# A change to a kernel

A Trainium2 kernel in Tile for eight cores. Each change is traced through the code before it is run; then its result is given, and at the end why.

## The inputs

From the reference program:

~~~python
D_MODEL = 1024
BATCH = 1
SEQ = 1024
DEPTH = 1
GRID_W = 64
CTX_LEN = 256
RET_HEADS = 4
RET_DK = D_MODEL // RET_HEADS
RET_DV = 2 * RET_DK
RET_CHUNK = 128
DIFF_DH = 64
DIFF_HEADS = D_MODEL // (2 * DIFF_DH)
DIFF_BLOCK = 128
D_FF = ((8 * D_MODEL // 3 + 127) // 128) * 128
CONV_W = 3
ROPE_BASE = 10000.0
LN_EPS = 1e-5
RET_Q = RET_HEADS * RET_DK
RET_V = RET_HEADS * RET_DV
DIFF_QK = DIFF_HEADS * 2 * DIFF_DH
DIFF_V = DIFF_HEADS * 2 * DIFF_DH
IN_SIZES = (RET_Q, RET_Q, RET_V, RET_V, DIFF_QK, DIFF_QK, DIFF_V, D_MODEL, D_MODEL)
N_IN = 2 * RET_Q + 2 * RET_V + 2 * DIFF_QK + DIFF_V + 2 * D_MODEL
kernel_name = 'hybrid_retention_diffattn_dit_layer'
_drawn_inputs = setup_float32
def setup_float32(seed: int = 0) -> dict:
    key = jax.random.key(0)
    ks = jax.random.split(key, 24)
    L, D = DEPTH, D_MODEL
    beta = (8.0 * DEPTH) ** -0.25
    def nrm(k, shape, scale):
        return scale * jax.random.normal(k, shape, jnp.float32)
    gamma0 = 1.0 - 2.0 ** (-5.0 - np.arange(RET_HEADS, dtype=np.float32))
    logit0 = jnp.asarray(np.log(gamma0 / (1.0 - gamma0)), jnp.float32)
    return {
        'x': nrm(ks[0], (BATCH, SEQ, D), 1.0),
        'c': nrm(ks[1], (BATCH, D), 1.0),
        'ctx': nrm(ks[2], (BATCH, CTX_LEN, D), 1.0),
        'c_ctx': nrm(ks[3], (D,), 1.0),
        'ln_in_g': 1.0 + nrm(ks[4], (D,), 0.02),
        'ln_in_b': nrm(ks[5], (D,), 0.02),
        'w_mod': nrm(ks[6], (L, D, 6 * D), 0.5 * D ** -0.5),
        'b_mod': nrm(ks[7], (L, 6 * D), 0.02),
        'w_in': nrm(ks[8], (L, D, N_IN), D ** -0.5),
        'b_gate': nrm(ks[9], (L, 2 * D), 0.02),
        'ret_decay_logit': logit0 + nrm(ks[10], (L, 2, RET_HEADS), 0.1),
        'diff_lambda': nrm(ks[11], (L, 4, DIFF_DH), 0.1),
        'diff_subln_g': 1.0 + nrm(ks[12], (L, 2 * DIFF_DH), 0.02),
        'w_ret_out': nrm(ks[13], (L, RET_V, D), RET_V ** -0.5),
        'w_diff_out': nrm(ks[14], (L, DIFF_V, D), DIFF_V ** -0.5),
        'w_o': nrm(ks[15], (L, D, D), beta * D ** -0.5),
        'ln1_g': 1.0 + nrm(ks[16], (L, D), 0.02),
        'ln1_b': nrm(ks[17], (L, D), 0.02),
        'w_up': nrm(ks[18], (L, D, 2 * D_FF), D ** -0.5),
        'conv_w': nrm(ks[19], (L, CONV_W, D_FF), CONV_W ** -0.5),
        'conv_b': nrm(ks[20], (L, D_FF), 0.02),
        'w_down': nrm(ks[21], (L, D_FF, D), beta * D_FF ** -0.5),
        'ln2_g': 1.0 + nrm(ks[22], (L, D), 0.02),
        'ln2_b': nrm(ks[23], (L, D), 0.02),
    }
def setup_float32(seed=0):
    import zlib
    import numpy as np
    out = dict(_drawn_inputs(seed))
    spreads = {}
    factors = {'ctx': 4.415,
     'c_ctx': 3.025,
     'ln_in_g': 2.85,
     'b_mod': 4.496,
     'b_gate': 49.618,
     'ret_decay_logit': 26.12,
     'diff_lambda': 8.0,
     'diff_subln_g': 64.0,
     'ln1_g': 7.673,
     'ln1_b': 7.745,
     'conv_b': 24.853,
     'ln2_g': 7.934,
     'ln2_b': 8.21,
     'ln_in_b': 5.235}
    for name, (base, spread) in spreads.items():
        noise = np.random.default_rng([zlib.crc32(name.encode()), seed]).standard_normal(out[name].shape)
        drawn = base * np.exp(spread * noise) if base else spread * noise
        out[name] = jnp.asarray(drawn.astype(out[name].dtype))
    for name, factor in factors.items():
        out[name] = (out[name] * factor).astype(out[name].dtype)
    return out
def setup_inputs():
    return {k: jnp.asarray(v).astype(jnp.bfloat16) for k, v in setup_float32(0).items()}
~~~

## The kernel

This version passes the check below. Parts that the changes do not touch are left out, as marked.

~~~python
import numpy as np
import ml_dtypes
from contextlib import ExitStack
import concourse.bass as bass
from concourse.libnrt import get_dma_mask_from_physical, logical_to_physical_core_id
from concourse.replica_groups import CoreAddress
from concourse import mybir
BF = mybir.dt.bfloat16
F32 = mybir.dt.float32
F32R = mybir.dt.float32r
F16 = mybir.dt.float16
AF = mybir.ActivationFunctionType
OP = mybir.AluOpType
AX = mybir.AxisListType.X
EPS = 1e-5
ALPHA = 2.0 ** 0.25
GROUP = [list(range(8))]
OFF_QR, OFF_KR, OFF_VR, OFF_GR = 0, 1024, 2048, 4096
OFF_QD, OFF_KD, OFF_VD, OFF_GATE = 6144, 7168, 8192, 9216
NFF = 22
NW = 8
NW2 = 8
C_COSR, C_SINR = 0, 1024
C_WV = 2048
C_QF, C_QB = 2052, 2308
C_DP, C_DN = 2564, 3076
C_END = 3588
def input_shard_spec():
    m = ("core_a", "core_b", "hbm")
    return {"x": (None, m, None), "ctx": (None, m, None)}
def _axial(head_dim):
    half = head_dim // 2
    inv = (10000.0 ** (-(np.arange(0, half, 2, dtype=np.float32) / half))).astype(np.float32)
    row = np.repeat(np.arange(16, dtype=np.float32), 64)
    col = np.tile(np.arange(64, dtype=np.float32), 16)
    return np.concatenate([row[:, None] * inv, col[:, None] * inv], axis=-1)
# ... lines 37 to 52 left out
def _table_d():
    ad = np.tile(_axial(64).T, (4, 1))
    return np.concatenate([np.cos(ad), np.sin(ad)], axis=1).astype(np.float16)
def _table_i():
    t = np.zeros((128, 256), np.float32)
    t[:, 0:128] = np.eye(128)
    for p in range(128):
        if p % 64 < 32:
            t[p + 32, 128 + p] = -1.0
        else:
            t[p - 32, 128 + p] = 1.0
    return t
def _route(arm, r):
    me = logical_to_physical_core_id(arm.logical, arm.node_id_4)
    to = logical_to_physical_core_id(arm.logical - arm.logical % 8 + r, arm.node_id_4)
    a = CoreAddress.from_physical(to)
    return a.pnc, a.rid, get_dma_mask_from_physical(me, to)
def kernel(tc, ins, outs):
    nc = tc.nc
    out = outs[0]
    V, S, G, T, SP = nc.vector, nc.scalar, nc.gpsimd, nc.tensor, nc.sync
# ... lines 74 to 87 left out
    with ExitStack() as es:
# ... lines 89 to 91 left out
        def B(name, dt=F32):
            return pp.tile([128, 512 if dt == F32 else 1024], dt, name=name, tag="B", bufs=8)
        def W(name, dt=BF):
            return wp.tile([128, 4096 if dt in (BF, F16) else 2048], dt, name=name, tag="W")
        def const(shape, dt, name):
            return cp.tile(shape, dt, name=name)
        def kv(ap, k=8):
            return ap.rearrange("p (k n) -> p k n", k=k)
        def rows(ap):
            return ap.rearrange("(n f) -> n f", f=128)
        def sync(a, b):
            tc.add_manual_dep(a.ins, b.ins.name, mybir.DependencyInfo(mybir.DependencyClass.Sync, mybir.DependencyReason.DATA), reason="pace")
        def after(a, b):
            tc.add_manual_dep(a.ins, b.ins.name, mybir.DependencyInfo(mybir.DependencyClass.NoSync, mybir.DependencyReason.DATA), reason="order")
        chain, gate = [], []
        def ld(o_, i_, depth=2):
            d = SP.dma_start(out=o_, in_=i_)
            if len(chain) >= depth:
                sync(d, chain[-depth])
            elif gate:
                sync(d, gate[0])
            chain.append(d)
            return d
# ... lines 115 to 117 left out
        tp = sEarly.enter_context(tc.sbuf_pool(name="tmp", bufs=2))
        def at(shape, dt, name):
            return ap_.tile(shape, dt, name=name)
        def et(shape, dt, name):
            return ep.tile(shape, dt, name=name)
# ... lines 123 to 126 left out
        identf = ep.tile([128, 256], F32, name="identf", tag="pt", bufs=10)
        SP.dma_start(out=identf[:], in_=tab_i[:, :])
        vecA = const([16, 128], BF, "vecA")
        S.dma_start(out=vecA[0:8, :], in_=rows(ins["c"][0]))
        S.dma_start(out=vecA[8:16, :], in_=rows(ins["c_ctx"][:]))
        lg = const([128, 2], BF, "lg")
        S.dma_start(out=lg[:], in_=ins["ret_decay_logit"][0][:, bass.ds(hd, 1)].rearrange("a b -> b a").partition_broadcast(128).rearrange("p b a -> p (b a)"))
# ... lines 134 to 141 left out
        for nm, ap, n in [("lig", ins["ln_in_g"][:], 8),
                          ("lib", ins["ln_in_b"][:], 8), ("bmod", ins["b_mod"][0], 48),
                          ("l1g", ins["ln1_g"][0], 8), ("l1b", ins["ln1_b"][0], 8)]:
# ... lines 145 to 148 left out
        ident = const([128, 128], BF, "ident")
# ... lines 150 to 157 left out
        HK = [(0, 3), (3, 6), (6, 8)]
# ... lines 159 to 164 left out
        G.memset(mhalf[:], -0.5)
        def rsqrt(dst, src, n, scale=None, np_=128):
            tmp = const([128, n], F32, "rs_" + dst.name)
            if scale is None:
                V.tensor_scalar(out=tmp[0:np_, :], in0=src, scalar1=EPS, scalar2=None, op0=OP.add)
            else:
                V.tensor_scalar(out=tmp[0:np_, :], in0=src, scalar1=scale, scalar2=EPS, op0=OP.mult, op1=OP.add)
            return G.tensor_tensor(out=dst[0:np_, :], in0=tmp[0:np_, :], in1=mhalf[0:np_, 0:n], op=OP.pow)
        mv = const([128, 2, 2], F32, "mv")
        xrow = const([128, 1024], F16, "xrow")
        crow = ep.tile([32, 1024], F16, name="crow", tag="pt", bufs=10)
        def ln_stats(a, src, np_):
            st = const([128, 2, 6], F32, "st%d" % a)
            bn = [V.bn_stats(st[0:np_, i, :], src[:, i * 512:(i + 1) * 512]) for i in range(2)]
            aggr = V.bn_aggr(mv[0:np_, a, :], st[0:np_].rearrange("p a b -> p (a b)"))
            rs = const([128, 1], F32, "rs0_%d" % a)
            return bn, aggr, rsqrt(rs, mv[0:np_, a, 1:2], 1, np_=np_), rs
# ... lines 182 to 190 left out
        ps = B("colps", BF)
# ... lines 192 to 196 left out
        V.tensor_scalar(out=ch[:], in0=colA[:], scalar1=0.5, scalar2=None, op0=OP.mult)
# ... lines 198 to 202 left out
        V.tensor_tensor(out=cond[:, :, 2:4].rearrange("p k s -> p s k"), in0=condf[:].rearrange("p (s k) -> p s k", s=2),
                        in1=cond[:, :, 0:2].rearrange("p k s -> p s k"), op=OP.subtract)
# ... lines 205 to 215 left out
        ps = B("modps")
# ... lines 217 to 224 left out
        V.tensor_scalar(out=crow[:], in0=cown, scalar1=mv[0:32, 1, 0:1], scalar2=rsc[0:32, :], op0=OP.subtract, op1=OP.mult)
        ps = B("psc", F16)
# ... lines 227 to 237 left out
        V.tensor_scalar(out=la[:], in0=lgf[:], scalar1=-1.0, scalar2=None, op0=OP.mult)
        V.tensor_tensor(out=lb_[:], in0=lgf[:], in1=la[:], op=OP.min)
        after(S.activation(le[:], lb_[:], AF.Exp), xca)
        S.activation(ll[:], le[:], AF.Ln, bias=1.0)
        V.tensor_scalar(out=lm[:], in0=lgf[:], scalar1=0.0, scalar2=None, op0=OP.min)
        V.tensor_tensor(out=ld_[:], in0=lm[:], in1=ll[:], op=OP.subtract)
        col1 = const([128, 80], F32, "col1")
        ps = B("colps", BF)
        T.transpose(ps[:, 0:80], vec1[:], ident[0:80, 0:80])
        V.tensor_copy(col1[:], ps[:, 0:80])
        def c1(nm):
            return col1[:, pos1[nm][0]:pos1[nm][1]]
        hT = at([128, 8, 1024], BF, "hT")
        hcT = at([128, 8, 256], BF, "hcT")
        qaug = [et([128, 1024], BF, "qaug%d" % c) for c in range(2)]
        kaug = [et([128, 1280], BF, "kaug%d" % c) for c in range(2)]
        bm = c1("bmod")
        GB = const([128, 2, 2, 8], F32, "GB")
        mdone = []
        cc0 = tc.collective(replica_groups=GROUP, shared_outs=[mod1r[:], hct] + hxt, sems=5)
        with cc0 as cc:
            incs = []
# ... lines 260 to 263 left out
            incc = cc.remote_dma_broadcast_einops(hct, cT16[:].rearrange("p k t -> p (k t)"), remote_sem=cc.sems[4], repeat="R p f -> S p R f")
            cc.wait_inc(cc.sems[3], incm, acquire=[mod1r[:]])
            m1 = mod1r[:].rearrange("p r (b s) -> p s (r b)", s=2)
            for s in range(2):
# ... lines 268 to 275 left out
            for i, (a, b) in enumerate(HK):
                cc.wait_inc(cc.sems[i], incs[i], acquire=[hxt[i]])
                hv = hxt[i].rearrange("p r (k t) -> p r k t", t=128)
                for k in range(a, b):
                    mdone.append(V.tensor_scalar(out=hT[:, k, :].rearrange("p (r t) -> p r t", r=8), in0=hv[:, :, k - a, :], scalar1=GB[:, 0, 0, k:k + 1], scalar2=GB[:, 0, 1, k:k + 1], op0=OP.mult, op1=OP.add))
            cc.wait_inc(cc.sems[4], incc, acquire=[hct])
            hv = hct.rearrange("p r (k t) -> p r k t", t=32)
            for k in range(8):
# ... lines 284 to 298 left out
        for nm, ap, n in [("bg", ins["b_gate"][0], 16), ("cb", ins["conv_b"][0], 22),
                          ("cw0", ins["conv_w"][0][0], 22), ("cw1", ins["conv_w"][0][1], 22),
                          ("cw2", ins["conv_w"][0][2], 22), ("sub", ins["diff_subln_g"][0], 1)]:
# ... lines 302 to 308 left out
        ld(wrv, w_in[:, :, bass.ds(par * (OFF_KR - OFF_QR) + hd * 256 + OFF_QR, 256)])
        ld(tabc, tab_r[:, 0:2048])
        tabr = ep.tile([128, 1024], BF, name="tabr", tag="pt", bufs=10)
        tabm = ep.tile([128, 1024], BF, name="tabm", tag="pt", bufs=10)
        SP.dma_start(out=tabr[:, 0:516], in_=tab_r[:, C_WV:C_DP])
        SP.dma_start(out=tabm[:], in_=tab_r[:, C_DP:C_END])
        wgate = []
        for i in range(3):
            w = W("wgate%d" % i)
            ld(kv(w[:]), w_in[:, :, OFF_GATE + i * 512:OFF_GATE + (i + 1) * 512])
            wgate.append(kv(w[:]))
        wm2 = W("wm2")
        wm2v = kv(wm2[:])
# ... lines 322 to 325 left out
        def hx(k, h):
            return hT[:, k, h * 512:(h + 1) * 512]
        def hc(k):
            return hcT[:, k, :]
        def htok(k, tt):
            return hT[:, k, tt * 128:(tt + 1) * 128] if tt < 8 else hcT[:, k, (tt - 8) * 128:(tt - 7) * 128]
        late = []
        vaug = et([128, 10, 129], BF, "vaug")
        late.append(G.memset(qaug[0][64:128, :], 0.0))
        late.append(G.memset(kaug[0][64:128, :], 0.0))
        late.append(G.memset(kaug[0][64:65, :], 1.0))
        late.append(G.memset(qaug[1][0:64, :], 0.0))
        late.append(G.memset(kaug[1][0:64, :], 0.0))
        late.append(G.memset(kaug[1][0:1, :], 1.0))
        late.append(G.memset(vaug[:, :, 128:129], 1.0))
        vr = at([128, 10, 256], BF, "vr")
        QK = at([128, 2, 2, 1280], BF, "QK")
# ... lines 343 to 348 left out
        oA = at([128, 8, 128], BF, "oA")
        yA = at([128, 8, 256], BF, "yA")
        ysA = at([128, 8, 6], F32, "ysA")
        ysT_ = const([128, 8, 6], F32, "ystR")
        sgA = at([128, 8, 256], BF, "sgA")
        oR = const([128, 8, 128], BF, "oR")
        wdif, wret, wo = [], [], []
        for lst, src, n, nm in [(wdif, w_dif, 2, "wdif"), (wret, w_ret, 4, "wret")]:
            for i in range(n):
                w = W("%s%d" % (nm, i))
                ld(w[:].rearrange("p (k n) -> p k n", k=4), src[:, i * 4:(i + 1) * 4, :])
                lst.append(w)
        ysR = W("ysR")
        V.memset(ysR[:, 0:1], 0.0)
        yR = ysR[:, 0:2048].rearrange("p (r f) -> p r f", r=8)
        sgR = ysR[:, 2048:4096].rearrange("p (r f) -> p r f", r=8)
# ... lines 365 to 367 left out
        def qk_mm(i, k):
            which, h = grp[i]
            T.matmul(qkps[i][:], wqkd[:, k, which * 128:(which + 1) * 128], hx(k, h), start=(k == 0), stop=(k == 7))
        rlast_ = []
        def rope_mul(i):
            which, h = grp[i]
            ab = []
            for o in range(2):
                t = tp.tile([128, 512], F32R, name="ropeab", tag="rf", bufs=4)
                V.tensor_tensor(out=t[:], in0=qkps[i][:], in1=tabd[:, o * 1024 + h * 512:o * 1024 + h * 512 + 512], op=OP.mult)
                ab.append(t)
            return ab
        def rope_dif(i, ab):
            which, h = grp[i]
            dstt = (qaug, kaug)[which]
            sl = slice(h * 512, h * 512 + 512)
            ps2 = B("rotps")
            T.matmul(ps2[:], identr[:], ab[0][:], start=True, stop=False)
            T.matmul(ps2[:], rotf[:], ab[1][:], start=False, stop=True)
            for c in range(2):
                pr = slice(c * 64, c * 64 + 64)
                rlast_.append(S.copy(dstt[c][pr, sl], ps2[pr, :]))
# ... lines 390 to 392 left out
        prev = None
# ... lines 394 to 406 left out
        def pull(t):
            while queue and t > 0:
                c, f = queue.pop(0)
                f()
                t -= c
        def u_v(tt):
            ps = B("vps")
            for k in range(8):
                T.matmul(ps[:, 0:384], htok(k, tt), wvv[:, k, :], start=(k == 0), stop=(k == 7))
            S.copy(vaug[:, tt, 0:128], ps[:, 0:128])
            S.copy(vr[:, tt, :], ps[:, 128:384])
        tg = const([128, 16, 128], BF, "tg")
        bgh = const([128, 16], F32, "bgh")
        def u_tg(ct):
            ps = B("gtps")
            wv_ = wgate[ct // 4]
            for k in range(8):
                T.matmul(ps[:, 0:128], wv_[:, k, (ct % 4) * 128:(ct % 4 + 1) * 128], hown[:, k, :], start=(k == 0), stop=(k == 7))
            S.activation(tg[:, ct, :], ps[:, 0:128], AF.Tanh, scale=0.5, bias=bgh[:, ct:ct + 1])
        def u_gr(tt):
            ps = B("gps")
            for k in range(8):
                T.matmul(ps[:, 0:256], htok(k, tt), wgv[:, k, :], start=(k == 0), stop=(k == 7))
            th = tp.tile([128, 256], BF, name="th")
            S.activation(th[:], ps[:, 0:256], AF.Tanh, scale=0.5)
            V.scalar_tensor_tensor(out=sgA[:, tt, :], in0=th[:], scalar=1.0, in1=ps[:, 0:256], op0=OP.add, op1=OP.mult)
        rraw = {}
        def own(j, sl):
            return QK[:, bass.ds(par, 1), j, sl].rearrange("p a f -> p (a f)")
        def u_qr(h, j):
# ... lines 437 to 440 left out
            raw = tp.tile([128, 512], BF, name="rraw%d" % j, tag="rt", bufs=5)
            V.tensor_scalar(out=raw[:], in0=ps[:], scalar1=0.25, scalar2=None, op0=OP.mult)
            rraw[j] = raw
            if j == 1:
                cos = tabc[:, C_COSR + h * 512:C_COSR + h * 512 + 512]
                sin = tabc[:, C_SINR + h * 512:C_SINR + h * 512 + 512]
                for j in range(2):
                    e = V if j == 0 else G
                    t1 = tp.tile([128, 512], BF, name="rt1%d" % j, tag="rt", bufs=5)
                    t2 = tp.tile([128, 512], BF, name="rt2%d" % j, tag="rt", bufs=5)
# ... lines 451 to 453 left out
        def u_kc(j):
            ps = B("kcps2")
            for k in range(8):
                T.matmul(ps[:, 0:256], wrv[:, k, j * 128:(j + 1) * 128], hc(k), start=(k == 0), stop=(k == 7))
            S.activation(own(j, slice(1024, 1280)), ps[:, 0:256], AF.Copy, scale=0.25)
        def swap_qk():
            with tc.collective(replica_groups=GROUP, shared_outs=[QK[:]], sems=1, stream="qk") as cc:
                for arm in tc.SwitchCoreId([mybir.EngineType.Pool], n=128):
                    rank = arm.logical % 8
                    pnc, rid, mask = _route(arm, rank ^ 1)
                    half = QK[:, rank % 2]
                    cc.remote_dma(half, half, remote_sem=cc.sems[0], pid=pnc, routing_id=rid, dma_engine_mask=mask)
                    cc.wait_inc(cc.sems[0], bin(mask).count("1"), acquire=[QK[:]])
        knat = at([128, 10, 256], BF, "knat")
        def u_kn(tt):
            ps = B("knps", BF)
            for j in range(2):
                T.transpose(ps[:, j * 128:(j + 1) * 128], kT[:, j, tt * 128:(tt + 1) * 128], ident[:])
            V.tensor_copy(knat[:, tt, :], ps[:, 0:256])
# ... lines 473 to 479 left out
        col2 = const([128, 105], F32, "col2")
        def c2(nm):
            return col2[:, pos2[nm][0]:pos2[nm][1]]
        lq = const([128, 2, 64], F32, "lq")
# ... lines 484 to 491 left out
        def small_params():
            ps = B("colps", BF)
            T.transpose(ps[:, 0:105], vec2[:], ident[0:105, 0:105])
            V.tensor_copy(col2[:], ps[:, 0:105])
            V.tensor_scalar(out=bgh[:], in0=c2("bg"), scalar1=0.5, scalar2=None, op0=OP.mult)
            after(V.tensor_tensor(out=lq[:], in0=dl[:, 0:4:2, :], in1=dl[:, 1:4:2, :], op=OP.mult), mdone[-1])
            V.tensor_reduce(ls[:], lq[:], axis=AX, op=OP.add)
            S.activation(lex[:], ls[:], AF.Exp)
            V.tensor_tensor(out=nlam[:], in0=lex[:, 1:2], in1=lex[:, 0:1], op=OP.subtract)
            V.tensor_scalar(out=nlam[:], in0=nlam[:], scalar1=-0.2, scalar2=None, op0=OP.add)
            V.tensor_scalar(out=sub8[:], in0=c2("sub"), scalar1=0.8, scalar2=None, op0=OP.mult)
        def decays():
            rlast = rlast_[-1]
            for s in range(2):
                after(S.activation(wvd[:, s * 2:s * 2 + 2], tabr[:, s * 2:s * 2 + 2], AF.Exp, scale=ld_[:, s:s + 1]), rlast)
                after(S.activation(qdec[:, s, :], tabr[:, 4 + s * 256:4 + (s + 1) * 256], AF.Exp, scale=ld_[:, s:s + 1]), rlast)
            after(S.activation(gC[:], ld_[:], AF.Exp, scale=256.0), rlast)
            mk1 = tp.tile([128, 512], BF, name="mk1", tag="rt", bufs=5)
            mk2 = tp.tile([128, 512], BF, name="mk2", tag="rt", bufs=5)
            after(S.activation(mk1[:], tabm[:, 0:512], AF.Exp, scale=ld_[:, 0:1]), rlast)
            after(S.activation(mk2[:], tabm[:, 512:1024], AF.Exp, scale=ld_[:, 1:2]), rlast)
            after(V.tensor_tensor(out=mk[:], in0=mk1[:], in1=mk2[:], op=OP.mult), mdone[-1])
            for r_ in range(2):
                d_ = mk[:, r_ * 384:r_ * 384 + 128]
                after(V.tensor_tensor(out=d_, in0=d_, in1=ident[:], op=OP.add), mdone[-1])
        def mx_unit(qt):
            for j in range(2):
                pss = []
                for c in range(2):
                    pr = slice(c * 64, c * 64 + 64)
                    ps = B("mxps")
                    T.matmul(ps[:], qaug[c][pr, qt * 128:(qt + 1) * 128], kaug[c][pr, j * 512:(j + 1) * 512], start=True, stop=True)
                    pss.append(ps)
                for c in range(2):
                    V.tensor_reduce(nmx[:, c, qt, j:j + 1], pss[c][:], axis=AX, op=OP.max, negate=True)
        def mx_ctx(q0):
            pss = []
            for c in range(2):
                ps = B("mxps")
                pss.append(ps)
            for j in range(2):
                for c in range(2):
                    pr = slice(c * 64, c * 64 + 64)
                    T.matmul(pss[c][:, j * 256:(j + 1) * 256], qaug[c][pr, (q0 + j) * 128:(q0 + j + 1) * 128], kaug[c][pr, 1024:1280], start=True, stop=True)
            for c in range(2):
                V.tensor_reduce(nmx[:, c, q0:q0 + 2, 2:3], pss[c][:].rearrange("p (a b) -> p a b", a=2), axis=AX, op=OP.max, negate=True)
        def mx_fin(half, mid):
            hs = slice(half * 4, half * 4 + 4)
            for c, colp in [(0, 64), (1, 0)]:
                V.tensor_reduce(Mz[:, hs, colp:colp + 1], nmx[:, c, hs, :], axis=AX, op=OP.min)
            mid()
            ps = B("mzps", BF)
            for j in range(4):
                T.transpose(ps[:, j * 128:(j + 1) * 128], Mz[:, half * 4 + j, :], ident[:])
            sl = slice(half * 512, half * 512 + 512)
            V.tensor_copy(qaug[0][64:65, sl], ps[64:65, 0:512])
            V.tensor_copy(qaug[1][0:1, sl], ps[0:1, 0:512])
        ssq = at([128, 8], F32, "ssq")
        P = {}
        def sc_unit(half, kt):
            sl = slice(half * 512, half * 512 + 512)
            pt = ep.tile([128, 2, 512], BF, name="pt", tag="pt", bufs=10)
            for c in range(2):
                ps = B("scps")
                T.matmul(ps[:], kaug[c][:, kt * 128:(kt + 1) * 128], qaug[c][:, sl], start=True, stop=True)
                S.activation(pt[:, c, :], ps[:], AF.Exp, scale=0.125)
            P[half, kt] = pt
        osb = {}
        def pv_unit(half, j):
            qt = half * 4 + j
            if j == 0:
                osb[half] = tp.tile([128, 4, 128], F32, name="osb", bufs=1)
            ob = osb[half]
            ps = B("pvps")
            pv = ps[:].rearrange("p (c f) -> p c f", c=2)
            for c in range(2):
                for kt in range(10):
                    T.matmul(pv[:, c, 0:129], P[half, kt][:, c, j * 128:(j + 1) * 128], vaug[:, kt, :], start=(kt == 0), stop=(kt == 9))
            rc = tp.tile([128, 2], F32, name="rc")
            V.reciprocal(rc[:], pv[:, :, 128])
            rl = tp.tile([128, 1], F32, name="rl")
            V.tensor_tensor(out=rl[:], in0=rc[:, 1:2], in1=nlam[:], op=OP.mult)
            o1 = tp.tile([128, 128], F32, name="o1")
            V.tensor_scalar(out=o1[:], in0=pv[:, 1, 0:128], scalar1=rl[:], scalar2=None, op0=OP.mult)
            V.scalar_tensor_tensor(out=ob[:, j, :], in0=pv[:, 0, 0:128], scalar=rc[:, 0:1], in1=o1[:], op0=OP.mult, op1=OP.add)
            sq = tp.tile([128, 128], BF, name="sq")
            S.activation(sq[:], ob[:, j, :], AF.Square, accum_out=ssq[:, qt:qt + 1])
        rss = {}
        def o_rs(half):
            rss[half] = const([128, 4], F32, "rso%d" % half)
            rsqrt(rss[half], ssq[:, half * 4:half * 4 + 4], 4, scale=1.0 / 128)
        def o_fin(half):
            rs = rss[half]
            ps = B("otps", BF)
            for j in range(4):
                on = tp.tile([128, 128], BF, name="on")
                V.tensor_scalar(out=on[:], in0=osb[half][:, j, :], scalar1=rs[:, j:j + 1], scalar2=None, op0=OP.mult)
                T.transpose(ps[:, j * 128:(j + 1) * 128], on[:], ident[:])
            V.tensor_scalar(out=oA[:, half * 4:half * 4 + 4, :].rearrange("p a b -> p (a b)"), in0=ps[:, 0:512], scalar1=sub8[:], scalar2=None, op0=OP.mult)
        Sb = [[None] * 4 for _ in range(2)]
        S32 = [tp.tile([128, 512], F32, name="S32_%d" % s, tag="rf", bufs=4) for s in range(2)]
        def st_unit(i, s):
# ... lines 594 to 597 left out
            for r_ in range(2):
                vt = tp.tile([128, 256], BF, name="vt%d" % r_)
# ... lines 600 to 612 left out
        def am_unit(n):
            ps = B("aps")
            for kt in range(2):
                for j in range(2):
                    T.matmul(ps[:, kt * 256:(kt + 1) * 256], kT[:, j, n * 256 + kt * 128:n * 256 + (kt + 1) * 128], qT[:, j, n * 256:(n + 1) * 256], start=(j == 0), stop=(j == 1))
            am = tp.tile([128, 512], BF, name="am", bufs=2)
            V.tensor_tensor(out=am[:], in0=ps[:], in1=mk[:], op=OP.mult)
            qf = tp.tile([128, 2, 2, 256], BF, name="qf", bufs=2)
            for s_ in range(2):
                for j in range(2):
                    V.tensor_tensor(out=qf[:, s_, j, :], in0=qT[:, j, n * 256:(n + 1) * 256], in1=qdec[:, s_, :], op=OP.mult)
            ams[n], qfs[n] = am, qf
        def y_unit(n):
            am, qf = ams[n], qfs[n]
            py = B("yps")
            for r_ in range(2):
                o = py[:, r_ * 256:(r_ + 1) * 256]
                for kt in range(2):
                    T.matmul(o, am[:, kt * 256 + r_ * 128:kt * 256 + (r_ + 1) * 128], vr[:, n * 2 + kt, :], start=(kt == 0), stop=False)
                for s in range(2):
                    for j in range(2):
                        T.matmul(o, qf[:, s, j, r_ * 128:(r_ + 1) * 128], Sb[s][n][:, j * 256:(j + 1) * 256], start=False, stop=(s == 1 and j == 1))
            S.copy(yA[:, n * 2:n * 2 + 2, :].rearrange("p a b -> p (a b)"), py[:])
            for r_ in range(2):
                V.bn_stats(ysA[:, n * 2 + r_, :], py[:, r_ * 256:(r_ + 1) * 256])
        mm = const([128, 32], F32, "mm")
        growt = [const([128, 1024], BF, "grow%d" % i) for i in range(2)]
        ones = const([128, 128], BF, "ones")
        late.append(V.memset(ones[:], 1.0))
        after(late[-1], mdone[-1])
        def u_mm():
            m2 = mod2r[:].rearrange("p r b -> p (r b)")
            V.tensor_tensor(out=mm[:], in0=m2, in1=bm[:, 16:48], op=OP.add)
        def u_grow(gi, half):
            lo, sc_ = ((0, 0.5), (24, 1.0))[gi]
            ps = B("growps")
            dgs = []
            for j in range(4):
                dg = tp.tile([128, 128], BF, name="dg", bufs=2)
                V.tensor_scalar(out=dg[:], in0=ident[:], scalar1=mm[:, lo + half * 4 + j:lo + half * 4 + j + 1], scalar2=sc_, op0=OP.mult, op1=OP.mult)
                dgs.append(dg)
            for j in range(4):
                T.matmul(ps[:, j * 128:(j + 1) * 128], ones[:], dgs[j][:], start=True, stop=True)
            S.copy(growt[gi][:, half * 512:(half + 1) * 512], ps[:])
        small_params()
        for qt in range(4):
            mx_unit(qt)
            pull(1.6)
        for q0 in range(0, 4, 2):
# ... lines 662 to 664 left out
        ps = B("mod2ps")
# ... lines 666 to 669 left out
        with tc.collective(replica_groups=GROUP, shared_outs=[mod2r[:]], sems=1) as cc:
            inc = cc.remote_dma_broadcast_einops(mod2r[:], mod2[:], remote_sem=cc.sems[0], repeat="R p f -> S p R f")
            cc.wait_inc(cc.sems[0], inc, acquire=[mod2r[:]])
        queue += qr_units
        for kt in range(10):
# ... lines 675 to 681 left out
        def early_pv():
            pv_unit(0, 0)
            pv_unit(0, 1)
# ... lines 685 to 690 left out
        u_mm()
        queue += tg_units
        o_rs(0)
        decays()
        for kt in range(10):
            sc_unit(1, kt)
            pull(1.0)
            if kt == 2:
                o_fin(0)
            if kt >= 6:
                u_grow((kt - 6) // 2, kt % 2)
        pull(100)
        queue += gr_units[:4]
        for tt in (8, 9):
# ... lines 705 to 721 left out
        with tc.collective(replica_groups=GROUP, shared_outs=[oR[:], ysR[:], ysT_[:]], sems=4, stream="a2a") as cc:
# ... lines 723 to 727 left out
            gate1 = G.memset(dummy[:], 0.0)
            after(gate1, cc.last_trigger)
            queue += gr_units[4:]
            am_unit(3)
            pull(2.0)
            y_unit(2)
            pull(100)
            i2 = cc.remote_dma_broadcast_einops(sgR, sgA[:], remote_sem=cc.sems[1], rearrange="R p S f -> S p R f")
            y_unit(3)
            i4 = cc.remote_dma_broadcast_einops(ysT_[:], ysA[:], remote_sem=cc.sems[3], rearrange="R p S f -> S p R f")
            i3 = cc.remote_dma_broadcast_einops(yR, yA[:], remote_sem=cc.sems[2], rearrange="R p S f -> S p R f")
            cc.wait_inc(cc.sems[0], i1, acquire=[oR[:]])
            gate2 = G.tensor_copy(dummy[:], oR[:, 0, 0:1])
            cc.wait_inc(cc.sems[1], i2, acquire=[sgR])
            cc.wait_inc(cc.sems[3], i4, acquire=[ysT_[:]])
            cc.wait_inc(cc.sems[2], i3, acquire=[yR])
        sEarly.close()
        wp2 = es.enter_context(tc.sbuf_pool(name="wring2", bufs=1, reuse_waits="tile"))
        tk = es.enter_context(tc.sbuf_pool(name="tok", bufs=1, reuse_waits="tile"))
        order = ["E0", "E1", "E2", "E3", "E4", "E5", "E6"] + (["E7"] if NW2 == 8 else []) + ["W"] * 7 + ["E0", "E1", "W", "E2", "E3", "E4", "E5", "E6"]
        def W2(name):
            t = order.pop(0)
            if t == "W":
                return wp.tile([128, 4096], BF, name=name, tag="W")
            return wp2.tile([128, 4096], BF, name=name, tag=t)
# ... lines 753 to 756 left out
        def tt_(shape, dt, name, bufs=1):
            return tk.tile(shape, dt, name=name, bufs=bufs)
        rowt = {}
        def load_rows(nms):
            for nm in nms:
                ap = ins[nm][:] if nm.startswith("ln_in") else ins[nm][0]
                rowt[nm] = tt_([128, 1024], BF, "row_" + nm)
                sync(SP.dma_start(out=rowt[nm][:], in_=ap.partition_broadcast(128)), gate2)
        def upload(base, name):
            res = []
            for i in range(6):
# ... lines 768 to 773 left out
                if name == "wupg" and i == 1:
                    gate[:] = [gate2]
                    chain.clear()
                    load_rows(["ln_in_g", "ln_in_b"])
                ld(wv_, w_up[:, :, base + i * 512:base + i * 512 + n])
                res.append(wv_)
            return res
        wgt = upload(2816, "wupg")
        GB2 = const([128, 2, 8], F32, "GB2")
        sc2 = const([128, 8], F32, "sc2c")
        V.tensor_scalar(out=sc2[:], in0=mm[:, 16:24], scalar1=1.0, scalar2=None, op0=OP.add)
        V.tensor_tensor(out=GB2[:, 0, :], in0=c1("l1g"), in1=sc2[:], op=OP.mult)
        tb3 = const([128, 8], F32, "tb3")
        V.tensor_tensor(out=tb3[:], in0=c1("l1b"), in1=sc2[:], op=OP.mult)
        V.tensor_tensor(out=GB2[:, 1, :], in0=tb3[:], in1=mm[:, 8:16], op=OP.add)
        axr = tt_([128, 1024], BF, "axr")
        V.tensor_tensor(out=axr[:], in0=xrow[:], in1=rowt["ln_in_g"][:], op=OP.mult)
        V.tensor_tensor(out=axr[:], in0=axr[:], in1=rowt["ln_in_b"][:], op=OP.add)
        V.tensor_scalar(out=axr[:], in0=axr[:], scalar1=ALPHA, scalar2=None, op0=OP.mult)
        mvy = tt_([128, 4, 2], F32, "mvy")
        for h in range(4):
            V.bn_aggr(mvy[:, h, :], ysT_[:, 2 * h:2 * h + 2, :].rearrange("p a b -> p (a b)"))
        rsy = const([128, 4], F32, "rsy")
        rsqrt(rsy, mvy[:, :, 1], 4)
        for ct in range(8):
            ps = B("ydps")
            for k in range(8):
                T.matmul(ps[:, 0:128], wdif[k // 4][:, (k % 4) * 1024 + ct * 128:(k % 4) * 1024 + (ct + 1) * 128], oR[:, k, :], start=(k == 0), stop=(k == 7))
            V.scalar_tensor_tensor(out=tg[:, 8 + ct, :], in0=tg[:, 8 + ct, :], scalar=1.0, in1=ps[:, 0:128], op0=OP.add, op1=OP.mult)
        ysT = tt_([128, 16, 128], BF, "ysT")
        for h in range(4):
            ys = tt_([128, 512], BF, "ys", bufs=2)
            V.scalar_tensor_tensor(out=ys[:], in0=yR[:, 2 * h:2 * h + 2, :].rearrange("p a b -> p (a b)"), scalar=mvy[:, h, 0:1], in1=sgR[:, 2 * h:2 * h + 2, :].rearrange("p a b -> p (a b)"), op0=OP.subtract, op1=OP.mult)
            dg = tt_([128, 128], BF, "dgy", bufs=2)
            V.tensor_scalar(out=dg[:], in0=ident[:], scalar1=rsy[:, h:h + 1], scalar2=0.5, op0=OP.mult, op1=OP.mult)
            ps = B("ystps")
            for j in range(4):
# ... lines 811 to 813 left out
        for ct in range(8):
# ... lines 815 to 819 left out
            V.tensor_tensor(out=zT[:, ct, :], in0=z1[:], in1=tg[:, 8 + ct, :], op=OP.add)
        def res_ln(ps, cuts, grow, res, name):
            r1 = tt_([128, 1024], BF, "ln_r")
            stt = tt_([128, len(ps), 6], F32, name + "st")
            for i in range(len(ps)):
                sl = slice(cuts[i], cuts[i + 1])
                V.tensor_tensor(out=r1[:, sl], in0=ps[i][:, 0:cuts[i + 1] - cuts[i]], in1=grow[:, sl], op=OP.mult)
                V.tensor_tensor(out=r1[:, sl], in0=r1[:, sl], in1=res[:, sl], op=OP.add)
                V.bn_stats(stt[:, i, :], r1[:, sl])
            mvv = tt_([128, 2], F32, name + "mv")
            V.bn_aggr(mvv[:], stt[:].rearrange("p a b -> p (a b)"))
            rs = const([128, 1], F32, name + "rs")
            rsqrt(rs, mvv[:, 1:2], 1)
            return r1, mvv, rs
        cuts = [0, 512, 768, 1024]
        ps = [B("mixps%d" % i) for i in range(3)]
        mxl = None
        for i in range(3):
            for k in range(8):
                mi = T.matmul(ps[i][:, 0:cuts[i + 1] - cuts[i]], zT[:, k, :], wo[k // 4][:, (k % 4) * 1024 + cuts[i]:(k % 4) * 1024 + cuts[i + 1]], start=(k == 0), stop=(k == 7))
                if mxl is not None:
                    after(mi, mxl)
            mxl = mi
        r1, mv1, rs1 = res_ln(ps, cuts, growt[0], axr, "ln1")
        xc1 = tt_([128, 1024], BF, "xc1")
        for i in range(2):
            sl = slice(i * 512, (i + 1) * 512)
            V.tensor_scalar(out=xc1[:, sl], in0=r1[:, sl], scalar1=mv1[:, 0:1], scalar2=None, op0=OP.subtract)
        dg1 = tt_([128, 128], BF, "dg1")
        V.tensor_scalar(out=dg1[:], in0=ident[:], scalar1=rs1[:], scalar2=None, op0=OP.mult)
# ... lines 850 to 863 left out
        with tc.collective(replica_groups=GROUP, shared_outs=[edges[:]], sems=1) as cc:
            inc = cc.remote_dma_broadcast_einops(edges[:, 1:9, :], edge[:].rearrange("p k t -> p (k t)"), remote_sem=cc.sems[0], repeat="R p f -> S p R f")
            cc.wait_inc(cc.sems[0], inc, acquire=[edges[:]])
        ev = edges[:].rearrange("p s (k t) -> p s k t", t=2)
        V.tensor_copy(h2[:, :, 0:1], ev[:, bass.ds(pid, 1), :, 1:2].rearrange("p s k t -> p (s k) t"))
# ... lines 869 to 880 left out
        V.tensor_scalar(out=ax1[:], in0=xc1[:], scalar1=rs1[:], scalar2=ALPHA, op0=OP.mult, op1=OP.mult)
# ... lines 882 to 893 left out
        for g3 in range(8):
# ... lines 895 to 915 left out
            V.tensor_tensor(out=act[:, g3 * 3:g3 * 3 + n, :], in0=ge[:, 0:n, :], in1=gat[:, g3 * 3:g3 * 3 + n, :], op=OP.mult)
        V.tensor_tensor(out=ax1[:], in0=ax1[:], in1=rowt["ln1_g"][:], op=OP.mult)
        V.tensor_scalar(out=rowt["ln1_b"][:], in0=rowt["ln1_b"][:], scalar1=ALPHA, scalar2=None, op0=OP.mult)
        V.tensor_tensor(out=ax1[:], in0=ax1[:], in1=rowt["ln1_b"][:], op=OP.add)
        cuts = [0, 512, 768, 1024]
        ps = [B("dnps%d" % i) for i in range(3)]
        dnl = None
        for i in range(3):
            for t in range(NFF):
                dn = T.matmul(ps[i][:, 0:cuts[i + 1] - cuts[i]], act[:, t, :], wdn[t // 4][:, t % 4, cuts[i]:cuts[i + 1]], start=(t == 0), stop=(t == NFF - 1))
                if dnl is not None and (i == 2 or t >= 12):
                    after(dn, dnl)
            dnl = dn
        r2, mv2, rs2 = res_ln(ps, cuts, growt[1], ax1, "ln2")
        o = out[0].rearrange("(t p) d -> p t d", p=128)
        with tc.collective(replica_groups=GROUP, shared_outs=[e[:] for e in every], sems=2, stream="fin") as cc:
            prev = None
            for i in range(2):
                sl = slice(i * 512, (i + 1) * 512)
# ... lines 935 to 938 left out
                for arm in tc.SwitchCoreId([mybir.EngineType.Pool], n=128):
# ... lines 940 to 942 left out
                    if rank == 0:
                        n = 0
                        for r in range(8):
                            me = logical_to_physical_core_id(arm.logical + r, arm.node_id_4)
                            to = logical_to_physical_core_id(arm.logical, arm.node_id_4)
                            n += bin(get_dma_mask_from_physical(me, to)).count("1")
                        cc.wait_inc(cc.sems[i], n, acquire=[every[i][:]])
                    elif i == 1:
                        lt = cc.last_trigger
# ... lines 952 to 958 left out
~~~

## The check

Each version is built for the chip and then run in the instruction-level simulator with its race detector on. The run must end, and the outputs must be finite and agree with the reference within bounds. A version can fail by a data race, a semaphore race, a deadlock, NaN or inf, wrong values, a read of memory that it has not written, or a refusal by the build. The simulator fills memory that was never written with NaN and refuses most reads of bytes that still belong to an earlier tile. Tile gives a tile its slot at its first write; tiles of one tag take their slots in the order in which the code first writes them, while other ready work may be reordered; a deadlock over slots is found when the kernel is built.

## Change 1, to the kernel above

~~~diff
--- before.py
+++ after.py
@@ -249,6 +249,7 @@
             return col1[:, pos1[nm][0]:pos1[nm][1]]
         hT = at([128, 8, 1024], BF, "hT")
         hcT = at([128, 8, 256], BF, "hcT")
+        vaug = et([128, 10, 129], BF, "vaug")
         qaug = [et([128, 1024], BF, "qaug%d" % c) for c in range(2)]
         kaug = [et([128, 1280], BF, "kaug%d" % c) for c in range(2)]
         bm = c1("bmod")
@@ -312,6 +313,7 @@
         tabm = ep.tile([128, 1024], BF, name="tabm", tag="pt", bufs=10)
         SP.dma_start(out=tabr[:, 0:516], in_=tab_r[:, C_WV:C_DP])
         SP.dma_start(out=tabm[:], in_=tab_r[:, C_DP:C_END])
+        lnin = [const([128, 1024], BF, "lnin%d" % i) for i in range(2)]
         wgate = []
         for i in range(3):
             w = W("wgate%d" % i)
@@ -330,7 +332,6 @@
         def htok(k, tt):
             return hT[:, k, tt * 128:(tt + 1) * 128] if tt < 8 else hcT[:, k, (tt - 8) * 128:(tt - 7) * 128]
         late = []
-        vaug = et([128, 10, 129], BF, "vaug")
         late.append(G.memset(qaug[0][64:128, :], 0.0))
         late.append(G.memset(kaug[0][64:128, :], 0.0))
         late.append(G.memset(kaug[0][64:65, :], 1.0))
@@ -352,6 +353,8 @@
         ysT_ = const([128, 8, 6], F32, "ystR")
         sgA = at([128, 8, 256], BF, "sgA")
         oR = const([128, 8, 128], BF, "oR")
+        for t, nm in zip(lnin, ("ln_in_g", "ln_in_b")):
+            ld(t[:], ins[nm][:].partition_broadcast(128))
         wdif, wret, wo = [], [], []
         for lst, src, n, nm in [(wdif, w_dif, 2, "wdif"), (wret, w_ret, 4, "wret")]:
             for i in range(n):
@@ -501,7 +504,7 @@
             V.tensor_scalar(out=nlam[:], in0=nlam[:], scalar1=-0.2, scalar2=None, op0=OP.add)
             V.tensor_scalar(out=sub8[:], in0=c2("sub"), scalar1=0.8, scalar2=None, op0=OP.mult)
         def decays():
-            rlast = rlast_[-1]
+            rlast = lastexp[0]
             for s in range(2):
                 after(S.activation(wvd[:, s * 2:s * 2 + 2], tabr[:, s * 2:s * 2 + 2], AF.Exp, scale=ld_[:, s:s + 1]), rlast)
                 after(S.activation(qdec[:, s, :], tabr[:, 4 + s * 256:4 + (s + 1) * 256], AF.Exp, scale=ld_[:, s:s + 1]), rlast)
@@ -548,13 +551,16 @@
             V.tensor_copy(qaug[1][0:1, sl], ps[0:1, 0:512])
         ssq = at([128, 8], F32, "ssq")
         P = {}
+        lastexp = {}
         def sc_unit(half, kt):
             sl = slice(half * 512, half * 512 + 512)
             pt = ep.tile([128, 2, 512], BF, name="pt", tag="pt", bufs=10)
             for c in range(2):
                 ps = B("scps")
                 T.matmul(ps[:], kaug[c][:, kt * 128:(kt + 1) * 128], qaug[c][:, sl], start=True, stop=True)
-                S.activation(pt[:, c, :], ps[:], AF.Exp, scale=0.125)
+                e_ = S.activation(pt[:, c, :], ps[:], AF.Exp, scale=0.125)
+            if kt == 9:
+                lastexp[half] = e_
             P[half, kt] = pt
         osb = {}
         def pv_unit(half, j):
@@ -624,36 +630,23 @@
             ams[n], qfs[n] = am, qf
         def y_unit(n):
             am, qf = ams[n], qfs[n]
-            py = B("yps")
             for r_ in range(2):
-                o = py[:, r_ * 256:(r_ + 1) * 256]
+                py = B("yps")
+                o = py[:, 0:256]
                 for kt in range(2):
                     T.matmul(o, am[:, kt * 256 + r_ * 128:kt * 256 + (r_ + 1) * 128], vr[:, n * 2 + kt, :], start=(kt == 0), stop=False)
                 for s in range(2):
                     for j in range(2):
                         T.matmul(o, qf[:, s, j, r_ * 128:(r_ + 1) * 128], Sb[s][n][:, j * 256:(j + 1) * 256], start=False, stop=(s == 1 and j == 1))
-            S.copy(yA[:, n * 2:n * 2 + 2, :].rearrange("p a b -> p (a b)"), py[:])
-            for r_ in range(2):
-                V.bn_stats(ysA[:, n * 2 + r_, :], py[:, r_ * 256:(r_ + 1) * 256])
+                S.copy(yA[:, n * 2 + r_, :], o)
+                V.bn_stats(ysA[:, n * 2 + r_, :], o)
         mm = const([128, 32], F32, "mm")
-        growt = [const([128, 1024], BF, "grow%d" % i) for i in range(2)]
         ones = const([128, 128], BF, "ones")
         late.append(V.memset(ones[:], 1.0))
         after(late[-1], mdone[-1])
         def u_mm():
             m2 = mod2r[:].rearrange("p r b -> p (r b)")
             V.tensor_tensor(out=mm[:], in0=m2, in1=bm[:, 16:48], op=OP.add)
-        def u_grow(gi, half):
-            lo, sc_ = ((0, 0.5), (24, 1.0))[gi]
-            ps = B("growps")
-            dgs = []
-            for j in range(4):
-                dg = tp.tile([128, 128], BF, name="dg", bufs=2)
-                V.tensor_scalar(out=dg[:], in0=ident[:], scalar1=mm[:, lo + half * 4 + j:lo + half * 4 + j + 1], scalar2=sc_, op0=OP.mult, op1=OP.mult)
-                dgs.append(dg)
-            for j in range(4):
-                T.matmul(ps[:, j * 128:(j + 1) * 128], ones[:], dgs[j][:], start=True, stop=True)
-            S.copy(growt[gi][:, half * 512:(half + 1) * 512], ps[:])
         small_params()
         for qt in range(4):
             mx_unit(qt)
@@ -697,8 +690,6 @@
             pull(1.0)
             if kt == 2:
                 o_fin(0)
-            if kt >= 6:
-                u_grow((kt - 6) // 2, kt % 2)
         pull(100)
         queue += gr_units[:4]
         for tt in (8, 9):
@@ -731,20 +722,20 @@
             am_unit(3)
             pull(2.0)
             y_unit(2)
+            y_unit(3)
             pull(100)
-            i2 = cc.remote_dma_broadcast_einops(sgR, sgA[:], remote_sem=cc.sems[1], rearrange="R p S f -> S p R f")
-            y_unit(3)
             i4 = cc.remote_dma_broadcast_einops(ysT_[:], ysA[:], remote_sem=cc.sems[3], rearrange="R p S f -> S p R f")
             i3 = cc.remote_dma_broadcast_einops(yR, yA[:], remote_sem=cc.sems[2], rearrange="R p S f -> S p R f")
+            i2 = cc.remote_dma_broadcast_einops(sgR, sgA[:], remote_sem=cc.sems[1], rearrange="R p S f -> S p R f")
             cc.wait_inc(cc.sems[0], i1, acquire=[oR[:]])
             gate2 = G.tensor_copy(dummy[:], oR[:, 0, 0:1])
-            cc.wait_inc(cc.sems[1], i2, acquire=[sgR])
             cc.wait_inc(cc.sems[3], i4, acquire=[ysT_[:]])
             cc.wait_inc(cc.sems[2], i3, acquire=[yR])
+            cc.wait_inc(cc.sems[1], i2, acquire=[sgR])
         sEarly.close()
         wp2 = es.enter_context(tc.sbuf_pool(name="wring2", bufs=1, reuse_waits="tile"))
         tk = es.enter_context(tc.sbuf_pool(name="tok", bufs=1, reuse_waits="tile"))
-        order = ["E0", "E1", "E2", "E3", "E4", "E5", "E6"] + (["E7"] if NW2 == 8 else []) + ["W"] * 7 + ["E0", "E1", "W", "E2", "E3", "E4", "E5", "E6"]
+        order = ["E3", "E0", "E1", "E2", "E4", "E5", "E6", "E7"] + ["W"] * 7 + ["E3", "E0", "W", "E1", "E2", "E4", "E5", "E6"]
         def W2(name):
             t = order.pop(0)
             if t == "W":
@@ -774,7 +765,6 @@
                 if name == "wupg" and i == 1:
                     gate[:] = [gate2]
                     chain.clear()
-                    load_rows(["ln_in_g", "ln_in_b"])
                 ld(wv_, w_up[:, :, base + i * 512:base + i * 512 + n])
                 res.append(wv_)
             return res
@@ -786,20 +776,35 @@
         tb3 = const([128, 8], F32, "tb3")
         V.tensor_tensor(out=tb3[:], in0=c1("l1b"), in1=sc2[:], op=OP.mult)
         V.tensor_tensor(out=GB2[:, 1, :], in0=tb3[:], in1=mm[:, 8:16], op=OP.add)
-        axr = tt_([128, 1024], BF, "axr")
-        V.tensor_tensor(out=axr[:], in0=xrow[:], in1=rowt["ln_in_g"][:], op=OP.mult)
-        V.tensor_tensor(out=axr[:], in0=axr[:], in1=rowt["ln_in_b"][:], op=OP.add)
+        axr = lnin[0]
+        after(V.tensor_tensor(out=axr[:], in0=xrow[:], in1=lnin[0][:], op=OP.mult), lastexp[0])
+        V.tensor_tensor(out=axr[:], in0=axr[:], in1=lnin[1][:], op=OP.add)
         V.tensor_scalar(out=axr[:], in0=axr[:], scalar1=ALPHA, scalar2=None, op0=OP.mult)
         mvy = tt_([128, 4, 2], F32, "mvy")
         for h in range(4):
             V.bn_aggr(mvy[:, h, :], ysT_[:, 2 * h:2 * h + 2, :].rearrange("p a b -> p (a b)"))
         rsy = const([128, 4], F32, "rsy")
         rsqrt(rsy, mvy[:, :, 1], 4)
+        growt, dgs = [], []
+        for gi in range(2):
+            lo, sc_ = ((0, 0.5), (24, 1.0))[gi]
+            growt.append(tt_([128, 1024], BF, "grow%d" % gi))
+            dgs.append(tt_([128, 8, 128], BF, "dg%d" % gi))
+            for j in range(8):
+                V.tensor_scalar(out=dgs[gi][:, j, :], in0=ident[:], scalar1=mm[:, lo + j:lo + j + 1], scalar2=sc_, op0=OP.mult, op1=OP.mult)
+        def u_grow(gi, prev):
+            for half in range(2):
+                ps = B("growps")
+                for j in range(4):
+                    g_ = T.matmul(ps[:, j * 128:(j + 1) * 128], ones[:], dgs[gi][:, half * 4 + j, :], start=True, stop=True)
+                    after(g_, prev)
+                S.copy(growt[gi][:, half * 512:(half + 1) * 512], ps[:])
         for ct in range(8):
             ps = B("ydps")
             for k in range(8):
-                T.matmul(ps[:, 0:128], wdif[k // 4][:, (k % 4) * 1024 + ct * 128:(k % 4) * 1024 + (ct + 1) * 128], oR[:, k, :], start=(k == 0), stop=(k == 7))
+                ydl = T.matmul(ps[:, 0:128], wdif[k // 4][:, (k % 4) * 1024 + ct * 128:(k % 4) * 1024 + (ct + 1) * 128], oR[:, k, :], start=(k == 0), stop=(k == 7))
             V.scalar_tensor_tensor(out=tg[:, 8 + ct, :], in0=tg[:, 8 + ct, :], scalar=1.0, in1=ps[:, 0:128], op0=OP.add, op1=OP.mult)
+        u_grow(0, ydl)
         ysT = tt_([128, 16, 128], BF, "ysT")
         for h in range(4):
             ys = tt_([128, 512], BF, "ys", bufs=2)
@@ -831,15 +836,16 @@
             rs = const([128, 1], F32, name + "rs")
             rsqrt(rs, mvv[:, 1:2], 1)
             return r1, mvv, rs
-        cuts = [0, 512, 768, 1024]
-        ps = [B("mixps%d" % i) for i in range(3)]
+        cuts = [0, 256, 512, 768, 1024]
+        ps = [B("mixps%d" % i) for i in range(4)]
         mxl = None
-        for i in range(3):
+        for i in range(4):
             for k in range(8):
                 mi = T.matmul(ps[i][:, 0:cuts[i + 1] - cuts[i]], zT[:, k, :], wo[k // 4][:, (k % 4) * 1024 + cuts[i]:(k % 4) * 1024 + cuts[i + 1]], start=(k == 0), stop=(k == 7))
                 if mxl is not None:
                     after(mi, mxl)
             mxl = mi
+        u_grow(1, mxl)
         r1, mv1, rs1 = res_ln(ps, cuts, growt[0], axr, "ln1")
         xc1 = tt_([128, 1024], BF, "xc1")
         for i in range(2):
@@ -917,15 +923,15 @@
         V.tensor_tensor(out=ax1[:], in0=ax1[:], in1=rowt["ln1_g"][:], op=OP.mult)
         V.tensor_scalar(out=rowt["ln1_b"][:], in0=rowt["ln1_b"][:], scalar1=ALPHA, scalar2=None, op0=OP.mult)
         V.tensor_tensor(out=ax1[:], in0=ax1[:], in1=rowt["ln1_b"][:], op=OP.add)
-        cuts = [0, 512, 768, 1024]
+        cuts = [0, 512, 832, 1024]
         ps = [B("dnps%d" % i) for i in range(3)]
-        dnl = None
-        for i in range(3):
-            for t in range(NFF):
+        prev = None
+        for i, ts in [(1, range(0, 11)), (2, range(0, 11)), (0, range(NFF)), (1, range(11, NFF)), (2, range(11, NFF))]:
+            for t in ts:
                 dn = T.matmul(ps[i][:, 0:cuts[i + 1] - cuts[i]], act[:, t, :], wdn[t // 4][:, t % 4, cuts[i]:cuts[i + 1]], start=(t == 0), stop=(t == NFF - 1))
-                if dnl is not None and (i == 2 or t >= 12):
-                    after(dn, dnl)
-            dnl = dn
+                if prev is not None:
+                    after(dn, prev)
+            prev = dn
         r2, mv2, rs2 = res_ln(ps, cuts, growt[1], ax1, "ln2")
         o = out[0].rearrange("(t p) d -> p t d", p=128)
         with tc.collective(replica_groups=GROUP, shared_outs=[e[:] for e in every], sems=2, stream="fin") as cc:
~~~

### Trace

1. The diff, hunk by hunk.
 - `vaug` is created earlier, in the same pool `ep`.
 - `lnin`: two const tiles [128,1024] BF, 2,048 B per partition each.
 - `ld` loads `ln_in_g` and `ln_in_b` into `lnin` before the `wdif` loads.
 - `decays`: `rlast` becomes `lastexp[0]`.
 - `sc_unit` records `lastexp[half]` at `kt == 9`.
 - `y_unit`: one PSUM tile "yps" per `r_`, using 256 columns each.
 - `growt` and `u_grow` move from const/`tp` to pool `tk`, and their calls move late.
 - All-to-all: `y_unit(3)` comes before `pull(100)`; `i2` is sent and waited for last.
 - `order` starts with E3.
 - `load_rows(["ln_in_g", "ln_in_b"])` is dropped; `axr` becomes `lnin[0]`.
 - `mixps`: four pieces of 256. `dnps`: cuts 512/832, matmuls in five chained runs.

2. `vaug`. Its first write is still the memset of column 128 or the copies in `u_v`. Only the place of the `tile()` call moves, and a tile takes its slot at its first write. This closes.

3. `lnin`. Written by `ld(t[:], ins[nm][:].partition_broadcast(128))` and read by `in1=lnin[0][:]` and `in1=lnin[1][:]`, so the write precedes the read under the same name. In const, 2 × 2,048 B arrive and the old `growt`, also 2 × 2,048 B, leaves: net 0. In `tk`, two rows and `axr` leave (6,144 B), while two grow tiles and `dg0` (6,144 B) arrive, and the slot of tag `dg1`, which an unchanged tile of 256 B already has, grows to 2,048 B: net +1,792 B. The total of that region cannot be formed from the printed lines.

4. `decays` and `lastexp`. Does the name exist when it is read? `lastexp = {}` stands before `sc_unit`, and `decays()` is called after `o_rs(0)`. `o_rs(0)` reads `ssq[:, 0:4]`, which `pv_unit(0, j)` fills, and `pv_unit(0, j)` looks up `P[0, kt]` for `kt` 0 to 9. So `sc_unit(0, 9)` has run in the trace and `lastexp[0]` is its second Exp (c = 1). The body of the first `kt` loop is left out, but the ten `P[0, kt]` entries can come only from `sc_unit(0, kt)`. No missing name.

5. What does the new edge do to the slots of tag "pt"? Tiles of that tag in `ep`, `bufs=10`, in written order: `identf`, `crow`, `tabr`, `tabm` (printed), then `pt` for half 0, kt 0 to 9, then half 1. Other tiles of the tag in left-out lines could only add pressure.
 - `tabr` is first written by `SP.dma_start(out=tabr[:, 0:516], ...)` and `tabm` by the next line, both before any `pt`.
 - The printed readers of `tabr` are `S.activation(wvd[...], tabr[...])` and `S.activation(qdec[...], tabr[...])`; those of `tabm` are the `mk1` and `mk2` activations. All are in `decays`. A tile's slot is released only after all of its accessors.

6. Slots by hand, with only the four printed earlier tiles. At kt = 0, `tabr` and `tabm` hold two slots. `identf` and `crow` can be free, so eight remain. kt 0 to 7 fill them. kt = 8 needs a ninth and kt = 9 a tenth: these must be the slots of `tabr` and `tabm`.
 Could a half-0 `pt` be released instead? Its readers are the `pv_unit(0, j)` matmuls. Each `pt(0, kt)` is read by all four j, and each accumulation `for kt in range(10)` runs through kt = 9. `pt(0, 0)` is released only after `pv_unit(0, 3)`, c = 1, kt = 0. On the in-order TensorE that could be reordered by the scheduler ahead of other groups, so the question is whether all kt = 0 matmuls could run before kt = 9 exists. Tests in the next step.

7. The groups of `pv_unit` for j = 0 and c = 0, 1 share one bank `ps`; j = 1 to 3 use further `B` tiles. c = 0 and c = 1 both write all 128 partitions of one bank with `start` at kt = 0, so they touch the same PSUM tile in code order: c = 1's first matmul follows c = 0's kt = 9 matmul through the write dependency tracked on that bank. So c = 1 reads `pt(0, 0)` only after `P[0, 9]` has been written. Every half-0 `pt` is read by c = 1, hence none is released before `pt(0, 9)` exists. All ten half-0 tiles must therefore be live together, which takes all ten slots, those of `tabr` and `tabm` included.

8. Now the edges. `after(a, b)` with `a` the decay activation and `b = lastexp[0]` carries the argument order `add_manual_dep(a.ins, b.ins.name)`. Which way does it point? `sync(d, chain[-depth])` uses the same order to hold a new load behind an older one, so the first argument waits for the second. The decay activations follow the Exp of kt = 9.
 - The Exp of kt = 9 writes `pt(0, 9)`, whose slot waits for the release of `tabr` and `tabm`.
 - That release waits for the decay activations.
 - The decay activations wait for the Exp of kt = 9 (c = 1).
 This is a closed cycle. In the earlier code the second argument was `rlast_[-1]`, the last rope copy, which precedes all `sc_unit` work, so the decay activations could be pulled ahead and the two slots freed in time. The diff leaves `tag="pt", bufs=10` on `tabr` and `tabm` as context.

9. `y_unit`: each `py` is its own bank with one group open, kt then s, j, started at kt = 0 and ended at s = 1, j = 1. ScalarE and VectorE then both read it; the Trainium skill says two engines on one bank and quadrant collide, and Tile serializes same-bank pairs of two engines within a tensor. Closed.

10. All-to-all: `i1` to `i4` each keep their own semaphore; `i2` reads `sgA` after `pull(100)`. Only the place of `y_unit(3)` and the order of sends and waits change. Closed.

11. `u_grow`: four matmuls with `start=True` into disjoint columns of one bank. The flag clears bits, not data, as the Trainium skill states, and nothing accumulates there. `mm` is written in `u_mm`. Closed.

12. `dnps`: three separate banks, so interleaving groups 1, 2, 0, 1, 2 clears no other group's bits; `start` is at t = 0 and `stop` at t = 21, widths 512, 320, 192 within 512. `mixps` has four banks of 256. `order` has 8 + 7 + 8 = 23 entries, as before; its reuse depends on partly left-out `upload`, so nothing is concluded there.

13. Weighing. The slot cycle of step 8 holds on every schedule, since ten half-0 tiles need ten slots and two of them belong to tiles read only after the tenth is written. It would be found when the kernel is built, before any value is computed. No other place gave a fault. The forecast is a deadlock over the "pt" slots.

Verdict before the run: it deadlocks (chance of passing: 4 in 100).

### Result

The version deadlocked.

~~~text
concourse.bass_interp.DeadlockException: Deadlock detected!
Tile pt_903 (needed by I-906, InstActivation from kernel.py::561) is waiting for a slot of tag 'pt' (without tag= or offset=, a tile's tag is its name) of pool 'early' (bufs=10); all of that tag's slots are held by pt_693, pt_711, pt_741, pt_758, pt_787, pt_805, pt_845, pt_863, tabm_333, tabr_332.
Tile wret1_374 (needed by I-375, InstDMACopy from kernel.py::108) is waiting for a slot of tag 'W' of pool 'wring' (bufs=8); all of that tag's slots are held by wdif0_368, wdif1_370, wgate0_338, wgate1_340, wgate2_342, wgate3_346, wgr_314, wret0_372.
Tile scps_1341 (needed by I-1342, InstMatmult from kernel.py::560) is waiting for a slot of tag 'B' of pool 'ps' (bufs=8); all of that tag's slots are held by pvps_1263, pvps_1293, pvps_936, pvps_966, scps_904, scps_907, scps_911, scps_914.
If the tiles on a line above must be live at the same time, raise bufs= for their tag or give some of them another tag.
Core 0, ins I-377, InstDMACopy from kernel.py::108 deadlocked waiting for instruction I-375, InstDMACopy from kernel.py::108 to start in instruction I-377
Core 0, ins I-379, InstDMACopy from kernel.py::108 deadlocked waiting for instruction I-375, InstDMACopy from kernel.py::108 to complete in instruction I-379
Core 0, ins I-381, InstMemset from kernel.py::365 deadlocked waiting for instruction I-379, InstDMACopy from kernel.py::108 to start in instruction I-381
Core 0, ins I-913, InstActivation from kernel.py::561 deadlocked waiting for instruction I-906, InstActivation from kernel.py::561 to start in instruction I-913
Core 0, ins I-916, InstActivation from kernel.py::561 deadlocked waiting for instruction I-906, InstActivation from kernel.py::561 to start in instruction I-916
Core 0, ins I-945, InstMatmult from kernel.py::575 deadlocked waiting for instruction I-906, InstActivation from kernel.py::561 to complete in instruction I-945
[cut]
~~~

## Trying a fix

Step 8 found this cycle. `pt_903` is the tile of kt = 8, and I-906 its first Exp; the eight `pt` tiles listed are kt 0 to 7, beside `tabr_332` and `tabm_333`. The decays need an anchor among those eight: the second Exp of kt = 7.

~~~diff
--- before.py
+++ after.py
@@ -505,5 +505,5 @@
             V.tensor_scalar(out=sub8[:], in0=c2("sub"), scalar1=0.8, scalar2=None, op0=OP.mult)
         def decays():
-            rlast = lastexp[0]
+            rlast = decexp[0]
             for s in range(2):
                 after(S.activation(wvd[:, s * 2:s * 2 + 2], tabr[:, s * 2:s * 2 + 2], AF.Exp, scale=ld_[:, s:s + 1]), rlast)
@@ -553,4 +553,5 @@
         P = {}
         lastexp = {}
+        decexp = {}
         def sc_unit(half, kt):
             sl = slice(half * 512, half * 512 + 512)
@@ -560,4 +561,6 @@
                 T.matmul(ps[:], kaug[c][:, kt * 128:(kt + 1) * 128], qaug[c][:, sl], start=True, stop=True)
                 e_ = S.activation(pt[:, c, :], ps[:], AF.Exp, scale=0.125)
+            if kt == 7:
+                decexp[half] = e_
             if kt == 9:
                 lastexp[half] = e_
~~~

The Exp of kt = 7 needs only the eighth `pt` slot, so the decays can follow it and free `tabr` and `tabm` for kt = 8 and 9. No buffer or byte is added, and the multiply into `axr` keeps its anchor at kt = 9. The likely remaining risk is a fault that the deadlock hid: the `tk` tiles, 1,792 B larger, the new order of E slots, or the later sends. Chance of passing: 78 in 100.

The patched version passed the check.

The run confirms that an anchor at kt = 7 breaks the cycle, and that no fault behind the deadlock fails the check; it was not run on a chip. The patch cures the fault and keeps the decays behind most of half 0's Exps. It gives up holding them behind kt = 8 and 9. The anchor need not be among the eight: the version before change 1 used the last rope copy and passed. Another place to mend is the tag: slots of their own for `tabr` and `tabm`, at a cost in space not tried.

## Why change 1 failed

The rule is Tile's: a slot of a tag is freed only after all accessors of the tile in it, so a reader must not be ordered behind a write that needs its tile's slot. Before change 1, `rlast_[-1]` was a rope copy, which needs no `pt` slot. The decays could therefore read `tabr` and `tabm` while the Exps of kt = 8 and 9 still waited.

On a chip. The build stops while the instructions are being ordered, so no program exists and nothing reaches a chip.

The trace in hindsight. The forecast was right, with the true cause; steps 6 and 8 decided it. Step 8's last sentence is loose, since the diff's context prints the `tabm` line alone and the unchanged `tabr` line is not in it. Step 6's "`identf` and `crow` can be free" was a guess, which the result settles. Step 7's "through the write dependency tracked on that bank" means no wait: Tile gives two TensorE accesses to one bank of a tile no more than queue order, which is enough here. Its conclusion stands for this build, as the message shows all eight `pt` tiles held while four `pvps` tiles are open. That the rope copies precede `sc_unit`, as step 8 has it, rests partly on left-out lines. No second fault was named, and the patched version showed none.

To carry over. When an ordering edge is moved to a later instruction, check which pool tag's slots the held reader keeps, and whether the instruction it now waits for needs one of those slots, itself or through what it waits for.
